# A change to a kernel

A Trainium2 kernel in Tile. Each change is traced through the code before it is run; then its result is given, and at the end why.

## The inputs

From the reference program:

~~~python
D_MODEL = 1024
BATCH = 1
SEQ = 1024
DEPTH = 2
GRID_W = 64
CTX_LEN = 256
N_MIXERS = 2
RET_HEADS = 4
RET_QK_DIM = D_MODEL // RET_HEADS
RET_V_DIM = 2 * D_MODEL // RET_HEADS
RET_CHUNK = 128
DECAY_EXP_FWD = 5.0
DECAY_EXP_BWD = 5.5
ROPE_BASE = 10000.0
CONV_WIDTH = 3
FFN_HIDDEN = -(-8 * D_MODEL // (3 * 256)) * 256
N_RET_LAYERS = (DEPTH + N_MIXERS - 1) // N_MIXERS
N_CONV_LAYERS = DEPTH // N_MIXERS
EPS = 1e-6
kernel_name = "hybrid_retention_shortconv_dit"
_drawn_inputs = setup_inputs
def setup_inputs(seed: int = 0) -> dict:
    key = jax.random.key(seed)
    ks = jax.random.split(key, 20)
    D, F = D_MODEL, FFN_HIDDEN
    nrm = jax.random.normal
    f32 = jnp.float32
    return {
        "x": nrm(ks[0], (BATCH, SEQ, D), f32),
        "c": nrm(ks[1], (BATCH, D), f32),
        "ctx": nrm(ks[2], (BATCH, CTX_LEN, D), f32),
        "c_ctx": nrm(ks[3], (D,), f32),
        "ada_w": nrm(ks[4], (DEPTH, D, 6 * D), f32) * (0.5 * D ** -0.5),
        "ada_b": nrm(ks[5], (DEPTH, 6 * D), f32) * 0.02,
        "norm_mix": 1.0 + 0.02 * nrm(ks[6], (DEPTH, D), f32),
        "norm_ffn": 1.0 + 0.02 * nrm(ks[7], (DEPTH, D), f32),
        "ret_w_qkvg": nrm(ks[8], (N_RET_LAYERS, D, 6 * D), f32) * D ** -0.5,
        "ret_w_o": nrm(ks[9], (N_RET_LAYERS, 2 * D, D), f32) * (2 * D) ** -0.5,
        "conv_w_in": nrm(ks[10], (N_CONV_LAYERS, D, 3 * D), f32) * D ** -0.5,
        "conv_w": nrm(ks[11], (N_CONV_LAYERS, CONV_WIDTH, D), f32) * CONV_WIDTH ** -0.5,
        "conv_w_out": nrm(ks[12], (N_CONV_LAYERS, D, D), f32) * D ** -0.5,
        "ffn_w1": nrm(ks[13], (DEPTH, D, F), f32) * D ** -0.5,
        "ffn_w3": nrm(ks[14], (DEPTH, D, F), f32) * D ** -0.5,
        "ffn_w2": nrm(ks[15], (DEPTH, F, D), f32) * F ** -0.5,
        "final_norm": 1.0 + 0.02 * nrm(ks[16], (D,), f32),
    }
def setup_inputs(seed=0):
    import zlib
    import numpy as np
    out = dict(_drawn_inputs(seed))
    spreads = {}
    factors = {'norm_mix': 3.885, 'norm_ffn': 6.457, 'final_norm': 2.85}
    for name, (base, spread) in spreads.items():
        noise = np.random.default_rng([zlib.crc32(name.encode()), seed]).standard_normal(out[name].shape)
        drawn = base * np.exp(spread * noise) if base else spread * noise
        out[name] = __import__('jax').numpy.asarray(drawn.astype(out[name].dtype))
    for name, factor in factors.items():
        out[name] = (out[name] * factor).astype(out[name].dtype)
    return out
~~~

## The kernel

This version passes the check below. Parts that the changes do not touch are left out, as marked.

~~~python
from collections import deque
from contextlib import ExitStack
import numpy as np
import concourse.bass as bass
import concourse.tile as tile
from concourse import mybir
from concourse._compat import with_exitstack
from concourse.masks import make_identity
F32 = mybir.dt.float32
F32R = mybir.dt.float32r
I32 = mybir.dt.int32
AF = mybir.ActivationFunctionType
ALU = mybir.AluOpType
P = 128
D = 1024
T = 1024
CTX = 256
TB = 512
NTB = T // TB
KT = D // P
HEADS = 4
DK = 256
DV = 512
NCH = T // P
NCX = CTX // P
FH = 2816
FT = FH // P
EPS = 1e-6
OT = HEADS * DV // P
ADA = ((0, 2), (0, 4), (0, 3), (0, 5), (1, 1), (1, 0), (1, 2), (1, 4), (1, 3), (1, 5))
C_ADAB = 0
C_NMIX = 96
C_NFFN = 112
C_FIN = 128
C_CONV = 136
N_COLS = 160
N_UNITS = 38
N_EXTRA = 6
N_TILES = 12
W_AHEAD = 8
G_AHEAD = 3
ADA_EARLY = 42
ADA_AT = 36
@with_exitstack
def hybrid_kernel(ctx: ExitStack, tc: tile.TileContext, a: dict):
    nc = tc.nc
    const = ctx.enter_context(tc.tile_pool(name="const", bufs=1))
    up = ctx.enter_context(tc.tile_pool(name="up", bufs=N_UNITS))
    tp = ctx.enter_context(tc.tile_pool(name="tp", bufs=N_TILES))
    sm = ctx.enter_context(tc.tile_pool(name="sm", bufs=4))
    dr = ctx.enter_context(tc.tile_pool(name="dr", bufs=1, space=bass.MemoryType.DRAM))
    pp = ctx.enter_context(
        tc.tile_pool(name="pp", bufs=8, space=bass.MemoryType.PSUM, reuse_waits="tile")
    )
    def unit():
        return up.tile([P, 2, 512], F32R, tag="u", name="u")
    def raw():
        return up.tile([P, 1024], F32, tag="u", name="raw")
    def ttile():
        return tp.tile([P, 512], F32, tag="t", name="tt")
    first_phase = ExitStack()
    extra = {"e": first_phase.enter_context(tc.tile_pool(name="ep", bufs=N_EXTRA))}
    def raw2():
        return extra["e"].tile([P, 1024], F32, tag="e", name="raw2")
    def next_phase():
        first_phase.close()
        extra["l"] = ctx.enter_context(tc.tile_pool(name="lp", bufs=2 * N_EXTRA))
    def ttile2():
        return extra["l"].tile([P, 512], F32, tag="l", name="t2")
    def bank():
        return pp.tile([P, 512], F32, tag="p", name="ps")
    def in_order(dst, src):
        tc.keep_in_program_order(nc.sync.dma_start(dst, src))
    cc = const.tile([P, KT, 2], F32, name="cc")
    in_order(cc, a["cc"])
    cols = const.tile([P, N_COLS], F32, name="cols")
    in_order(cols, a["cols"])
    sc = const.tile([P, KT, 2], F32, name="sc")
    nc.scalar.activation(sc, cc, AF.Silu)
    sc4 = const.tile([P, KT, 4], F32R, name="sc4")
    nc.scalar.copy(sc4[:, :, :2], sc)
    nc.vector.tensor_sub(sc4[:, :, 2:], sc, sc4[:, :, :2].bitcast(F32))
    ident = const.tile([P, P], F32, name="ident")
    make_identity(nc, ident)
    ones = const.tile([P, P], F32, name="ones")
    nc.vector.memset(ones, 1.0)
    hooks = deque()
    def nothing():
        pass
    def unit_done(n=1):
        for _ in range(n):
            if hooks:
                work = hooks.popleft()
                work()
                if work is nothing:
                    return
    def flush():
        while hooks:
            hooks.popleft()()
    def split(dst_hi, dst_lo, src, negative=False):
        if negative:
            nc.scalar.activation(dst_hi, src, AF.Copy, scale=-1.0)
            nc.vector.scalar_tensor_tensor(
                dst_lo, src, -1.0, dst_hi.bitcast(F32), op0=ALU.mult, op1=ALU.subtract
            )
        else:
            nc.scalar.copy(dst_hi, src)
            nc.vector.tensor_sub(dst_lo, src, dst_hi.bitcast(F32))
    def mm3(ps, w_hi, w_lo, x_hi, x_lo, first, last, group=True):
        kw = {} if group else {"skip_group_check": True}
        nc.tensor.matmul(ps, w_hi, x_lo, start=first, stop=False, **kw)
        nc.tensor.matmul(ps, w_lo, x_hi, start=False, stop=False, **kw)
        nc.tensor.matmul(ps, w_hi, x_hi, start=False, stop=last, **kw)
    def rsqrt(dst, v, n):
        s = sm.tile([P, 8], I32, tag="rs_i", name="rs_i")
# ... lines 116 to 121 left out
        for _ in range(3):
            u = sm.tile([P, 8], F32, tag="rs_u", name="rs_u")
# ... lines 124 to 129 left out
            )
    def to_scale(s, gain):
        nc.vector.scalar_tensor_tensor(s, s, 1.0, gain, op0=ALU.add, op1=ALU.mult)
    mods = {k: const.tile([P, KT], F32, name=f"ada_{k[0]}_{k[1]}") for k in ADA}
    gains = {(0, 4): C_NFFN, (1, 1): C_NMIX + 8, (1, 4): C_NFFN + 8}
    c_row = const.tile([P, D], F32, name="c_row")
    ada_w, ada_sums = {}, {}
    def ada_load(t):
        if t < ADA_EARLY:
            r = raw()
            ada_w[t] = [r[:, :512], r[:, 512:]]
            (in_order if t < 2 else nc.sync.dma_start)(r, a["ada_t"][t])
        elif t < len(ADA) * KT:
            ada_w[t] = [ttile2(), ttile2()]
            for e in range(2):
                nc.sync.dma_start(ada_w[t][e], a["ada_t"][t][:, e * 512 : (e + 1) * 512])
    def ada_start():
        in_order(c_row, a["c_row"].to_broadcast([P, D]))
        nc.scalar.activation(c_row, c_row, AF.Silu)
        ada_load(0)
        ada_load(1)
    def ada_next():
        if not ada_w:
            return
        t = min(ada_w)
        if not ADA_EARLY - 2 <= t < ADA_EARLY:
            ada_load(t + 2)
        w = ada_w.pop(t)
        (i, n), ct = ADA[t // KT], t % KT
        if ct == 0:
            ada_sums[i, n] = sm.tile([P, 2, KT], F32, tag="ada", name="ada")
        sums = ada_sums[i, n]
        for e in range(2):
            k = slice(e * 512, (e + 1) * 512)
            nc.vector.scalar_tensor_tensor(
                w[e], w[e], 1.0, c_row[:, k], op0=ALU.mult, op1=ALU.mult,
                accum_out=sums[:, e, ct : ct + 1],
            )
        if ct == KT - 1:
            out = mods[i, n]
            o = C_ADAB + i * 48 + n * 8
            nc.vector.tensor_add(out, sums[:, 0], sums[:, 1])
            nc.vector.tensor_add(out, out, cols[:, o : o + KT])
            if (i, n) in gains:
                to_scale(out, cols[:, gains[i, n] : gains[i, n] + KT])
    def until(ready):
        while not ready():
            hooks.popleft()()
    def urgent(work):
        hooks.extendleft(reversed(work))
    def ada_loads(b):
        raws = [raw() for _ in range(4)]
        for q, r in enumerate(raws):
            in_order(r, a["ada_w"][b, :, q * 1024 : (q + 1) * 1024])
        return raws
    def ada_half(raws, whole=(3,)):
        pieces = []
        for q, r in enumerate(raws):
            if q in whole:
                pieces.append((r,))
                continue
            hi, lo = (unit().rearrange("p e x -> p (e x)") for _ in range(2))
            nc.scalar.copy(hi, r)
            nc.vector.tensor_sub(lo, r, hi.bitcast(F32))
            pieces.append((hi, lo))
        def products():
            ps = bank()
            for q, w in enumerate(pieces):
                for e in range(2):
                    kt, k = 2 * q + e, slice(e * 512, (e + 1) * 512)
                    for z, m in enumerate(w):
                        lhs, n = (sc[:, kt], 2) if len(w) == 1 else (sc4[:, kt], 4)
                        nc.tensor.matmul(
                            ps[:n], lhs, m[:, k], start=kt == 0 and z == 0, stop=kt == KT - 1,
                            skip_group_check=True,
                        )
            return ps
        return products
    def ada_turn(ps, out, b):
        row, cps = ttile(), bank()
        nc.scalar.copy(row[:4], ps[:4])
        for n in range(4):
            nc.tensor.transpose(
                cps[:, 4 * n : 4 * n + 4], row[:4, n * P : (n + 1) * P], ident[:4, :4]
            )
        v = cps[:, :16].rearrange("p (k v) -> p k v", v=4)
        o = C_ADAB + b * 4
        nc.vector.tensor_tensor(
            out, v[:, :, :2], cols[:, o : o + 4].unsqueeze(2).to_broadcast([P, 4, 2]), op=ALU.add
        )
        nc.vector.tensor_tensor(out, out, v[:, :, 2:], op=ALU.add)
    def sq_add(acc, h, first, n=512, eng=nc.vector):
        s = acc if first else ttile()
        ins = nc.scalar.activation(s[:, :n], h, AF.Square)
        if eng is nc.gpsimd:
            tc.keep_in_program_order(ins)
        if not first:
            eng.tensor_tensor(acc[:, :n], acc[:, :n], s[:, :n], op=ALU.add)
    def rstd(acc, nb, ps):
        for j in range(nb):
            nc.tensor.matmul(
                ps[:, j : j + 1], acc[:, j * P : (j + 1) * P], ones[:, 0:1],
                start=True, stop=True,
            )
        v = sm.tile([P, 8], F32, tag="rs_v", name="rs_v")
        nc.vector.tensor_scalar(
            v[:, :nb], ps[:, :nb], 1.0 / D, EPS, op0=ALU.mult, op1=ALU.add
        )
        y = sm.tile([P, 8], F32, tag="rs_y", name="rs_y")
        rsqrt(y[:, :nb], v[:, :nb], nb)
        return y
    def rstd_diag(acc, n):
        nb = n // P
        y = rstd(acc, nb, bank())
        dg = ttile()
        for j in range(nb):
            nc.vector.tensor_scalar(
                dg[:, j * P : (j + 1) * P], ident, y[:, j : j + 1], None, op0=ALU.mult
            )
        return dg
    def spread(dg, n):
        rb = bank()
        nc.tensor.matmul(rb[:, :n], ones, dg[:, :n], start=True, stop=True)
        return rb
    def grouped(steps, n):
        def run(i):
            for step in steps[i : i + n]:
                step()
        return [lambda i=i: run(i) for i in range(0, len(steps), n)]
    def in_parts(src):
        u = unit()
        split(u[:, 0], u[:, 1], src)
        return u
    S_X = {1: (0, 0), 2: (1, 0), 3: (1, 1)}
    S_ALL = range(1, 8)
    S_AHEAD = 4
    def x_parts(xc, n, kt, t):
        u = unit()
        split(u[:, 0], u[:, 1], t)
        xc[n][kt] = u
    def x_sums(xc, b, kt):
        x11, x12, x21, x22 = (b[kt + 4 * i, j] for i in range(2) for j in range(2))
        def step(n, dst, p, q):
            nc.vector.tensor_sub(dst, p, q)
            x_parts(xc, n, kt, dst)
        def seven():
            nc.vector.tensor_sub(x21, x21, x12)
            step(7, x12, x12, x11)
# ... lines 278 to 283 left out
    S_BATCH = (1, 2, 5, 6, 7, 3, 4)
    def winograd(xc, blocks, alloc=raw, order=(0, 1), also=nothing, batch=0):
        seq = [(p, n) for n in S_BATCH for p in range(batch)]
        steady = len(seq)
# ... lines 288 to 291 left out
        raws, ws = {}, {}
        def load(p, j):
            if p < len(blocks):
                r = alloc()
                src = blocks[p][0]
                nc.sync.dma_start(r, src[:, j * 1024 : (j + 1) * 1024])
                if p < batch and j:
                    nc.gpsimd.dma_start(r[:, :512], src[:, 1536:], accum_op=ALU.add)
                raws[p] = [*raws.get(p, ()), r[:, :512], r[:, 512:]]
        def loads_with(i):
            p, n = seq[i]
            if i < steady:
                if n == 2:
                    load(p, 1)
                if n == 4 and p < 2:
                    load(batch, p)
                return
            if n == (1 if alloc is raw else 5):
                load(p + 1, 0)
            if n == 5:
                load(p + 1, 1)
# ... lines 313 to 332 left out
        def loads():
            load(0, 0)
            if not batch:
                load(0, 1)
            for p in range(1, batch):
                load(p, 0)
# ... lines 339 to 341 left out
        )
    def winograd_products(xc, blocks, tail, seq, ws, weight, order, also, steady):
        banks, m = {}, {}
        for i, (p, n) in enumerate(seq):
# ... lines 346 to 374 left out
            if n == 4:
                consume(1, order[0], ps, False)
            if n == 3:
                t = m.pop((p, 6))
                nc.vector.tensor_add(t, t, ps)
                consume(0, order[1], t, True)
            also()
            unit_done(2 if i < steady and n in (1, 2) else 1)
    def spilled(name, *counts, shape=(P, 512)):
        if not counts:
            return dr.tile(list(shape), F32, name=name)
        return [spilled(f"{name}_{i}", *counts[1:], shape=shape) for i in range(counts[0])]
    def parts_d(name, *counts):
        return spilled(name, *counts, shape=(P, 2, 512))
    def store_parts(dst, src, own):
        hi, lo = ttile().bitcast(F32R), (src if own else ttile()).bitcast(F32R)
        nc.scalar.copy(hi, src)
        nc.vector.tensor_sub(lo, src, hi.bitcast(F32))
        nc.gpsimd.dma_start(dst[:, 0], hi.bitcast(F32))
        nc.gpsimd.dma_start(dst[:, 1], lo.bitcast(F32))
    q_d = parts_d("q_d", HEADS, 2, NTB)
    k_d = spilled("k_d", HEADS, (NCH + NCX) // 2)
# ... lines 397 to 399 left out
    vp_d = parts_d("vp_d", HEADS // 2, NCH)
    og_d = spilled("og_d", HEADS, NTB, shape=(P, 4, 512))
    os_d = spilled("os_d", 4, HEADS // 2, shape=(P, 4, 512))
    x_d = spilled("x_d", 7, FT // 2)
    h_d = spilled("h_d", KT, NTB)
    def piece(src):
        out = []
        for e in range(2):
            r = raw2()
            in_order(r, src[:, e * 1024 : (e + 1) * 1024])
            out += [r[:, :512], r[:, 512:]]
        return out
    ct = [ttile() for _ in range(KT // 2)]
    for t, src in zip(ct, a["cxT"]):
        nc.scalar.dma_start(t, src)
    ch = [ct[kt // 2][:, (kt % 2) * CTX : (kt % 2 + 1) * CTX] for kt in range(KT)]
    acc = ttile()
    sh1 = const.tile([P, KT, 2], F32, name="sh1")
    s1 = const.tile([P, KT, 2], F32, name="s1")
    blocks = [ada_loads(2), ada_loads(3)]
    scale = [ada_half(blocks[0])]
    for k2, t in enumerate(ct):
        if k2 == 0:
            nc.scalar.activation(acc, t, AF.Square)
        else:
            sq_add(acc, t, False)
    nc.vector.tensor_add(acc[:, :CTX], acc[:, :CTX], acc[:, CTX:])
    scale.append(ada_half(blocks[1]))
    ada_turn(scale[0](), s1[:, :4], 2)
    box = {"dg": rstd_diag(acc, CTX)}
    ctx_blocks = [a["w_kc"][0, j] for j in range(2)]
    ctx_blocks += [a["w_v"][h // 2, h % 2] for h in range(HEADS)]
    ctx_seq = [(b, e) for e in range(2) for b in range(2)]
    ctx_seq += [(b, e) for b in range(2, len(ctx_blocks)) for e in range(2)]
    c_raws, c_ws, ac = {}, {}, {}
    def ctx_load(n):
        if n < len(ctx_seq):
            b, e = ctx_seq[n]
            c_raws[n] = piece(ctx_blocks[b][e])
    def ctx_weight(n, k):
        if n < len(ctx_seq):
            c_ws[n, k] = in_parts(c_raws[n][k])
    def ctx_tokens(kts):
        for kt in kts:
            if kt % 2 == 0:
                box["x"] = unit()
            h = ch[kt]
            ac[kt] = box["x"][:, :, (kt % 2) * CTX : (kt % 2 + 1) * CTX]
            sh = sh1[:, kt, 1:2]
            nc.scalar.activation(ac[kt][:, 0], h, AF.Identity, bias=sh)
            nc.vector.scalar_tensor_tensor(
                ac[kt][:, 1], h, sh, ac[kt][:, 0].bitcast(F32), op0=ALU.add, op1=ALU.subtract
            )
    ctx_load(0)
    blocks = [ada_loads(0), ada_loads(1)]
    shift = [ada_half(blocks[0])]
    ada_turn(scale[1](), s1[:, 4:], 3)
    to_scale(s1, cols[:, C_NMIX : C_NMIX + 8].unsqueeze(2).to_broadcast([P, KT, 2]))
    rb = spread(box["dg"], CTX)
    for kt, h in enumerate(ch):
        nc.vector.scalar_tensor_tensor(
            h, h, s1[:, kt, 1:2], rb[:, :CTX], op0=ALU.mult, op1=ALU.mult
        )
    for k in range(4):
        ctx_weight(0, k)
    ctx_load(1)
    ctx_load(2)
    ada_turn(shift[0](), sh1[:, :4], 0)
    ctx_tokens(range(4))
    shift.append(ada_half(blocks[1], ()))
    xr = [raw() for _ in range(KT)]
    xt = {(kt, tb): xr[kt][:, tb * TB : (tb + 1) * TB] for kt in range(KT) for tb in range(NTB)}
    xc = {n: {} for n in S_ALL}
    def load_x(tb):
        for kt in range(KT):
            in_order(xt[kt, tb], a["xT"][kt, tb])
    def x_hooks(tb):
        box = {}
        def sq(k2):
            if k2 == 0:
                box["acc"] = ttile()
            for kt in (2 * k2, 2 * k2 + 1):
                sq_add(box["acc"], xt[kt, tb], kt == 0, TB, nc.gpsimd)
        def diag():
            box["dg"] = rstd_diag(box["acc"], TB)
        def mod(k2):
            if k2 == 0:
                box["rb"] = spread(box["dg"], TB)
            for kt in (2 * k2, 2 * k2 + 1):
                h = xt[kt, tb]
                nc.vector.scalar_tensor_tensor(
                    h, h, s1[:, kt, 0:1], box["rb"], op0=ALU.mult, op1=ALU.mult
                )
                nc.scalar.activation(h, h, AF.Identity, bias=sh1[:, kt, 0:1])
        return (
            [lambda k2=k2: sq(k2) for k2 in range(4)],
            [nothing, diag, nothing, nothing] + [lambda k2=k2: mod(k2) for k2 in range(4)],
        )
    x_made = {}
    def x_operand(n, kt):
        if n in S_X:
            i, j = S_X[n]
            x_parts(xc, n, kt, xt[kt + 4 * i, j])
            return
        if kt not in x_made:
            x_made[kt] = x_sums(xc, xt, kt)
        x_made[kt][n]()
    def operand_hooks(n):
        return [lambda kt=kt: x_operand(n, kt) for kt in range(4)]
    kdec = const.tile([P, HEADS, NCH + NCX, 2], F32, name="kdec")
    nc.scalar.dma_start(kdec, a["kdec"])
    odec = const.tile([P, HEADS, 2], F32, name="odec")
# ... lines 512 to 518 left out
    ss = [sm.tile([P, NCH], F32, name=f"ss{h}", bufs=1) for h in range(HEADS)]
    ys = [sm.tile([P, NCH], F32, name=f"ys{h}", bufs=1) for h in range(HEADS)]
    def chunk(n, d):
        return NCH + n if n < NCX else (n - NCX if d == 0 else NCH + NCX - 1 - n)
    def get(key, src):
        if key not in loaded:
            t = ttile2() if key[0] in roomy else ttile()
            nc.sync.dma_start(t, src)
            loaded[key] = t
    def load_update(h, n, d, keys=True):
        c = chunk(n, d)
        if keys:
            get(("k", h, c // 2, d), k_d[h][c // 2])
        if h < 2 or c >= NCH:
            get(("v", h, c), v_d[h][c])
    def load_read(h, n, d):
        if d == 0:
            load_update(h, n, d, False)
    def value(h, c):
        if (h, c) not in vs:
            v = loaded["v", h, c]
            t = unit()
            nc.scalar.copy(t[:, 0], v)
            nc.gpsimd.tensor_sub(t[:, 1], v, t[:, 0].bitcast(F32))
            vs[h, c] = t
    def prepare_update(h, n, d):
        c = chunk(n, d)
        k = loaded["k", h, c // 2, d][:, (c % 2) * DK : (c % 2 + 1) * DK]
        kd = kdec[:, h, c, d : d + 1]
        pool, tag = (up, "u") if h == 0 and n <= NCX else (tp, "t")
        t = pool.tile([P, 2, DK], F32R, tag=tag, name="kh")
        nc.scalar.activation(t[:, 0], k, AF.Copy, scale=kd)
        nc.vector.scalar_tensor_tensor(
            t[:, 1], k, kd, t[:, 0].bitcast(F32), op0=ALU.mult, op1=ALU.subtract
        )
        kh[h, n, d] = t
        value(h, c)
    def prepare_read(h, n, d):
        if d == 0:
            value(h, chunk(n, d))
    def load_parts(src):
        t = unit()
        nc.sync.dma_start(t.bitcast(F32), src)
        return t
    def load_value(h, n, d):
        c = chunk(n, d)
        if h >= 2 and c < NCH and (h, c) not in vs:
            vs[h, c] = load_parts(vp_d[h - 2][c])
    def load_queries(h, n, d):
        c = chunk(n, d)
        if (h, c // 4) not in qh:
            qh[h, c // 4] = [load_parts(q_d[h][m][c // 4]) for m in range(2)]
        if d == 0:
            load_value(h, n, d)
            if (h, c // 4) not in sh:
                sh[h, c // 4] = load_parts(s_d[h][c // 4])
# ... lines 575 to 617 left out
        nc.scalar.activation(sq, o, AF.Square, accum_out=ss[h][:, c : c + 1])
    def rms(h):
        vv = sm.tile([P, 8], F32, tag="rs_v", name="rs_v")
        nc.vector.tensor_scalar(vv, ss[h], 1.0 / DV, EPS, op0=ALU.mult, op1=ALU.add)
        rsqrt(ys[h], vv, NCH)
    def gate(h, c):
        if c < NCH:
            gt = ttile()
            nc.sync.dma_start(gt, g_d[h][c])
            gates[h, c] = gt
# ... lines 628 to 641 left out
    def o_finish():
        while o_late:
            o_late.pop()()
# ... lines 645 to 653 left out
        def part(*k):
            return o_parts[p, *k, c4 // 2]
        def store(dst, src):
            if c4 % 2:
                nc.gpsimd.dma_start(dst[:, c4 - 1 : c4 + 1].rearrange("p c x -> p (c x)"), src)
# ... lines 659 to 676 left out
    for h in range(HEADS):
        for n in range(NCX, steps):
            if n < steps - 1:
                nxt = [(h, n)]
            else:
                nxt = [(h + 1, m) for m in range(NCX)] if h + 1 < HEADS else []
            seq.append(((h, n), nxt))
    def ahead(i, on_read, on_update, d):
        if i < len(seq):
            if seq[i][0] is not None:
                on_read(*seq[i][0], d)
            for u in seq[i][1]:
                on_update(*u, d)
    roomy = ["v", "k"]
    def start():
        for i in range(3):
            for d in range(2):
                ahead(i, load_read, load_update, d)
        for d in range(2):
            ahead(0, prepare_read, prepare_update, d)
        roomy.remove("k")
    def ctx_out(b, t, ps):
        out = ttile()
        nc.scalar.copy(out, ps)
        if b >= 2:
            nc.scalar.dma_start(v_d[b - 2][NCH + t], out)
            return
        for e in range(2):
            nc.scalar.dma_start(
                k_d[2 * b + e][NCH // 2][:, t * DK : (t + 1) * DK], out[:, e * DK : (e + 1) * DK]
            )
    def ctx_layer(tail):
        load_x(0)
        for k in range(4):
            ctx_weight(1, k)
        ps, turn = {}, []
        for n, (b, e) in enumerate(ctx_seq):
            if e == 0:
                ps[b] = [bank() for _ in range(NCX)]
            if n == len(ctx_seq) - 2:
                urgent(tail)
            if n == 1:
                turn.append(shift[1]())
            ctx_load(n + 3)
            if n == 1:
                load_x(1)
            for k in range(4):
                if n == 1 and k == 2:
                    ada_turn(turn[0], sh1[:, 4:], 1)
                    ctx_tokens(range(4, KT))
                ctx_weight(n + 2, k)
                w, kt = c_ws.pop((n, k)), 4 * e + k
                for t in range(NCX):
                    x = ac[kt][:, :, t * P : (t + 1) * P]
                    mm3(
                        ps[b][t], x[:, 0], x[:, 1], w[:, 0], w[:, 1],
                        kt == 0, kt == KT - 1, False,
                    )
                if k % 2 == 1:
                    unit_done(2 if n > 3 and k == 1 else 1)
            if e:
                for t in range(NCX):
                    ctx_out(b, t, ps[b][t])
    T_ORDER = (2, 1, 5, 6, 7, 4, 3)
    T_PIECE = {2: ("12",), 1: ("11",), 5: ("21", "22")}
    def by_tokens(blocks):
        seq = [(p, n) for p in range(len(blocks)) for n in T_ORDER]
        raws, ws = {}, {}
        def load_piece(p, name):
            raws[p, name] = piece(blocks[p][0][int(name[0]) - 1, int(name[1]) - 1])
        def load(i):
            if i < len(seq):
                p, n = seq[i]
                for name in T_PIECE.get(n, ()):
                    load_piece(p, name)
            if 2 <= i < len(seq) + 2 and seq[i - 2][1] == 6:
                load_piece(seq[i - 2][0], "12")
        def weight(i, kt):
            if i < len(seq):
                p, n = seq[i]
                wa, wb, wc, wd = (
                    raws[p, k][kt] if (p, k) in raws else None for k in ("11", "12", "21", "22")
                )
                src = {1: wa, 2: wb, 3: wb, 4: wd, 5: wc, 6: wc}.get(n)
# ... lines 761 to 770 left out
        def loads():
            load(0)
            load(1)
        ahead = [loads] + [lambda kt=kt: weight(0, kt) for kt in range(4)]
        return ahead, lambda at={}: by_tokens_products(blocks, seq, ws, load, weight, at)
    def by_tokens_products(blocks, seq, ws, load, weight, at):
        banks, m = {}, {}
        for i, (p, n) in enumerate(seq):
# ... lines 779 to 784 left out
            for t in range(4):
# ... lines 786 to 811 left out
                if t % 2:
                    blocks[p][2]()
    def turned(h, c0, k2):
        ps = bank()
        for e in range(2):
            for m in range(2):
                o = e * DK + m * P
                nc.tensor.transpose(ps[:, o : o + P], k2[m][:, e * P : (e + 1) * P], ident)
        t = ttile()
        nc.scalar.copy(t, ps)
        nc.scalar.dma_start(k_d[h][c0 // 2], t)
    def scores(h, tb, qs, ks):
        ps = bank()
# ... lines 825 to 838 left out
    def load_rope():
        rope["t"] = [raw(), raw()]
        for e in range(2):
            nc.scalar.dma_start(rope["t"][e], a["rope"][:, e])
        mask_t = ttile()
        nc.scalar.dma_start(mask_t, a["mask"])
        rope["mask"] = mask_t.rearrange("p (h i) -> p h i", h=HEADS)
    def rotary(alloc, done):
        early = {}
        def consume(j, tb, ps, own):
# ... lines 849 to 859 left out
            nc.vector.tensor_tensor(out[1], ps, cos if j else sin, op=ALU.mult)
            def sums():
                if j:
                    nc.vector.tensor_sub(out[0], out[0], c)
                else:
                    nc.vector.tensor_sub(out[0], c, out[0])
                nc.vector.tensor_add(out[1], out[1], x)
                done(tb, out)
            urgent([nothing, sums])
        return consume
    def head_blocks(h):
        qs = {}
        def queries(tb, out):
            qs[tb] = out
            for m in range(2):
                store_parts(q_d[h][m][tb], out[m], False)
        def keys(tb, ks):
            def both():
                for e in range(2):
                    turned(h, tb * 4 + e * 2, [k[:, e * 2 * P : (e + 1) * 2 * P] for k in ks])
            hooks.extend([lambda: scores(h, tb, qs[tb], ks), both])
        return [
            (a["w_q"][h], rotary(raw2, queries)),
            (a["w_k"][h], rotary(raw, keys)),
        ]
    def valued(p):
        def consume(j, c, ps, own):
            if p:
                store_parts(vp_d[j][c], ps, own)
                return
            t = ps
            if not own:
                t = ttile()
                nc.scalar.copy(t, ps)
            nc.scalar.dma_start(v_d[j][c], t)
        return consume
    def gated(p):
        def consume(j, c, ps, own):
            t = ps if own else ttile()
            nc.scalar.activation(t, ps, AF.Silu)
            nc.scalar.dma_start(g_d[2 * p + j][c], t)
        return consume
    (sq0, mod0), (sq1, mod1) = x_hooks(0), x_hooks(1)
    hooks.extend([nothing] * 3 + sq0 + mod0)
    for f, g in zip(sq1, operand_hooks(2)):
        hooks.extend([f, g])
    hooks.extend(operand_hooks(1) + mod1)
    for n in T_ORDER[2:]:
        hooks.extend(operand_hooks(n))
    v_ahead, v_products = by_tokens(
        [(a["w_v"][p], valued(p), ada_next if p else nothing) for p in range(2)]
    )
    qk_ahead, qk_products = winograd(
        xc, [x for h in range(HEADS) for x in head_blocks(h)], raw2
    )
    g_ahead, g_products = by_tokens([(a["w_g"][p], gated(p), ada_next) for p in range(2)])
    last = 2 * len(T_ORDER) - 1
    def close():
        next_phase()
        start()
    ctx_layer(v_ahead)
    hooks.append(ada_start)
    v_products({last - 1: load_rope, last: lambda: urgent(qk_ahead)})
    mask = rope["mask"]
    qk_products(S_AHEAD + 1, lambda: urgent(g_ahead))
    rope.clear()
    g_products({last: close})
    H = {}
    D_OUT = {1: (0, 0), 5: (1, 1), 6: (0, 1), 3: (0, 1), 7: (1, 1), 2: (0, 0), 4: (1, 0)}
    D_AHEAD = 3
    TOKENS = slice(0, TB)
    LATER = slice(0, TB // 2), slice(TB // 2, TB)
    D_LOADS = 3
    D_FIRST = (1, 5, 6)
    def down(src, nh, w, gate, residual, order, consume, then=(), last=False):
        seq = [(n, i) for n in (1, 5, 6, 3, 7, 4, 2) for i in range(nh)]
        wr, ws, xl, xs, accs = {}, {}, {}, {}, {}
        def w_load(k, half):
            if k not in wr:
                wr[k] = raw()
            c = slice(half * 512, (half + 1) * 512)
            nc.sync.dma_start(wr[k][:, c], w[k][:, c])
        def w_add(i):
            nc.gpsimd.dma_start(wr[i][:, 512:], w[nh + i][:, 512:], accum_op=ALU.add)
        loaded = [0]
        def x_loads(end, must=False):
            while loaded[0] < min(end, len(seq)):
                m = loaded[0]
# ... lines 948 to 975 left out
        def load_h():
            for kt in range(4, KT):
                H[kt, order[0]] = ttile2()
                nc.sync.dma_start(H[kt, order[0]], residual(kt, order[0]))
        def update(n, kt, tb, ps, t):
            g = gate[:, kt : kt + 1]
            if n in D_FIRST:
                h = H[kt, tb] = ttile() if n == 1 else ttile2()
                nc.scalar.activation(h, ps, AF.Copy, scale=g)
                nc.gpsimd.dma_start(h, residual(kt, tb), accum_op=ALU.add)
            else:
                h, ps = H[kt, tb][:, t], ps[:, t]
                nc.vector.scalar_tensor_tensor(h, ps, g, h, op0=ALU.mult, op1=ALU.add)
        def norm_steps(tb):
            box = {}
            def diag():
                box["dg"] = rstd_diag(accs[tb], TB)
            def bank_of(i, step):
                if i == 0:
                    box["rb"] = spread(box["dg"], TB)
                step(box["rb"])
            return [diag, nothing] + [lambda i=i, f=f: bank_of(i, f) for i, f in enumerate(consume(tb))]
        def complete(kt, tb, t):
            h = H[kt, tb]
            if tb not in accs:
                accs[tb] = ttile()
                nc.scalar.activation(accs[tb], h, AF.Square)
            else:
                sq_add(accs[tb][:, t], h[:, t], False, t.stop - t.start)
            if not last:
                nc.scalar.dma_start(h_d[kt][tb], h)
        ahead = [lambda i=i: w_load(i, 0) for i in range(nh)]
        ahead[3:3] = [lambda: x_loads(D_LOADS)]
        ahead += [lambda m=m: operands(m) for m in range(D_AHEAD)]
        def step(ps, c, w, x, t, first, end):
            k = slice(c * P, (c + 1) * P)
            mm3(ps[:, t], w[:, 0, k], w[:, 1, k], x[:, 0, t], x[:, 1, t], first, end, False)
        def run():
            banks, kept = {}, []
            def finished(n, c, ps, t):
                j, r = D_OUT[n]
                kt, tb = 4 * j + c, order[r]
                update(n, kt, tb, ps, t)
                if n in (3, 7, 2, 4):
                    complete(kt, tb, t)
                if last and n in (2, 4):
                    result_tile(kt, t)
# ... lines 1023 to 1083 left out
    def h_of(kt, tb):
        return h_d[kt][tb]
    def x_steps(n_pairs):
        parts, have = {}, set()
        def put(n, pr, t):
            (nc.scalar if n < 4 else nc.gpsimd).dma_start(x_d[n - 1][pr], t)
            have.add((n, pr))
# ... lines 1091 to 1097 left out
                def one():
                    nc.vector.tensor_sub(x12, x12, x11)
                    put(5, pr, x12)
                    t2.append(ttile2())
                    nc.vector.tensor_sub(t2[0], x22, x12)
                    put(6, pr, t2[0])
                def two():
                    nc.vector.tensor_sub(x11, t2[0], x11)
                    put(7, pr, x11)
                    t4.append(ttile2())
                    nc.vector.tensor_sub(t4[0], x21, t2[0])
                    put(4, pr, t4[0])
                hooks.extend([nothing] * (4 if pr == 0 else 0) + [one, two])
        return take, lambda n, pr: x_d[n - 1][pr] if (n, pr) in have else None
    def modulator(up, s, sh):
        xc, _, _, order = up
        box = {}
        def one(kt, tb, rb):
            i, j = kt // 4, order.index(tb)
            h, k = H[kt, tb], slice(kt, kt + 1)
            nc.vector.scalar_tensor_tensor(h, h, s[:, k], rb, op0=ALU.mult, op1=ALU.mult)
            if i == j:
                nc.scalar.activation(h, h, AF.Identity, bias=sh[:, k])
            else:
                nc.scalar.activation(h, h, AF.Identity, bias=box["sh"][:, k], scale=-1.0)
            if (i, j) != (0, 1):
                x_parts(xc, {(0, 0): 1, (1, 0): 2, (1, 1): 3}[i, j], kt % 4, h)
        def steps(tb):
            if not box:
                box["sh"] = sm.tile([P, KT], F32, tag="nsh", name="nsh", bufs=2)
                nc.vector.tensor_scalar(box["sh"], sh, -1.0, None, op0=ALU.mult)
            return [lambda rb, kt=kt: one(kt, tb, rb) for kt in range(KT)]
        return steps
    def up_layer(blocks, batch, order, also=nothing):
        xc = {n: {} for n in S_ALL}
        ahead, products = winograd(xc, blocks, raw, order, also, batch)
# ... lines 1134 to 1137 left out
            def add(dst, src):
                for d, t in zip(dst, src):
                    nc.gpsimd.dma_start(d, t, accum_op=ALU.add)
            def operands(n, x):
                return [lambda kt=kt: x_parts(xc, n, kt, x[kt]) for kt in range(4)]
# ... lines 1143 to 1154 left out
    def ffn(i, order):
        sv = {}
        take, src = x_steps(FT // 2)
        def pair(pr):
            def act(j, tb, ps, own):
                t = ps if own else ttile()
                nc.scalar.activation(t, ps, AF.Silu)
                sv[pr, j, tb] = t
            def mul(j, tb, ps, own):
                t = sv.pop((pr, j, tb))
                nc.vector.tensor_tensor(t, t, ps, op=ALU.mult)
                take(pr, j, order.index(tb), t)
            return [(a["w1"][i, pr], act), (a["w3"][i, pr], mul)]
        count = iter(range(10**6))
        def also():
            n = next(count)
            if i == 0 and n == ADA_AT:
                ada_load(ADA_EARLY)
                ada_load(ADA_EARLY + 1)
            elif n > ADA_AT and n % 3 == 0:
                ada_next()
        blocks = [x for pr in range(FT // 2) for x in pair(pr)]
        return up_layer(blocks, 4, order, also), src
    def ffn_down(i, up, src, consume, then=(), last=False):
        ahead, run = down(
            src, FT // 2, a["w2"][i], mods[i, 5], h_of, up[3], consume, then, last
        )
        up[2](grouped(ahead, 3))
        run()
    def result(tb):
        def one(kt, rb):
            t = ttile()
            nc.vector.scalar_tensor_tensor(
                t, H[kt, tb], cols[:, C_FIN + kt : C_FIN + kt + 1], rb,
                op0=ALU.mult, op1=ALU.mult,
            )
            nc.sync.dma_start(a["outT"][kt * P : (kt + 1) * P], t)
        return [lambda rb, kt=kt: one(kt, rb) for kt in range(KT)]
    r_banks = {}
    half = KT // 2
    def result_turn(kt, t):
        for tt in range(t.start // P, t.stop // P):
            k = tt, kt // half
            if k not in r_banks:
                r_banks[k] = bank()
            o = kt % half * P
            nc.tensor.transpose(
                r_banks[k][:, o : o + P], H[kt, 1][:, tt * P : (tt + 1) * P], ident
            )
    def result_tile(kt, t):
        h = H[kt, 1][:, t]
        nc.scalar.activation(h, h, AF.Copy, scale=cols[:, C_FIN + kt : C_FIN + kt + 1])
    def result_norm(acc, t):
        return rstd(acc[:, t], (t.stop - t.start) // P, bank())
    def result_end(y, t):
        t0 = t.start // P
        for e in (1, 0):
            for tt in range(t0, t.stop // P):
                r = ttile()
                ps, f = r_banks.pop((tt, e)), y[:, tt - t0 : tt - t0 + 1]
                if tt % 2:
                    nc.scalar.activation(r, ps, AF.Copy, scale=f)
                else:
                    nc.vector.tensor_scalar(r, ps, f, None, op0=ALU.mult)
                nc.sync.dma_start(a["out"][tt * P : (tt + 1) * P, e * 512 : (e + 1) * 512], r)
    def conv_tap(k, ft):
        o = C_CONV + k * 8 + ft
        return cols[:, o : o + 1]
    cx = {}
    def conv_blocks(pr):
        def gates_c(j, tb, ps, own):
            t = ps
            if not own:
                t = ttile()
                nc.scalar.copy(t, ps)
            cx[pr, j, tb] = t
        def gated_x(j, tb, ps, own):
            t = cx[pr, j, tb]
            nc.vector.tensor_tensor(t, t, ps, op=ALU.mult)
            gated.add((j, tb))
        held, gated = {}, set()
        def conv(j, tb, ps, own):
            held[j, tb] = ps
            for k in [k for k in held if {(k[0], 0), (k[0], 1)} <= gated]:
                conv_one(*k, held.pop(k))
# ... lines 1240 to 1263 left out
    def o_src(n, i):
        p, b = i // 4, i % 4
        k, tb = S_X.get(n, (0 if n == 5 else 1, 0))
        if 2 * p + k not in o_ready:
            return None
        src = og_d[2 * p + k][tb] if n in S_X else os_d[{5: 0, 6: 1, 7: 2, 4: 3}[n]][p]
        return src[:, :, b * P : (b + 1) * P]
# ... lines 1271 to 1274 left out
    for i, (r, _) in enumerate(seq):
# ... lines 1276 to 1312 left out
    scale = DK**-0.5
# ... lines 1314 to 1333 left out
def _blocks(w, nk):
    return w.reshape(nk, P, -1, 2, P).transpose(2, 1, 3, 0, 4).reshape(-1, P, nk * 256)
def _col(v):
    return v.reshape(-1, KT, P).transpose(2, 0, 1).reshape(P, -1)
def _layout(i):
# ... lines 1339 to 1341 left out
    wk = [w[:, D + h * DK : D + (h + 1) * DK][:, perm] for h in range(HEADS)]
    def pieces(x):
        x = x.reshape(2, 4, P, -1, 2, 512).transpose(3, 4, 0, 2, 1, 5)
        return x.reshape(-1, 2, 2, P, 2048)
    def rows(w):
        return w.reshape(-1, P, w.shape[-1])
    def paired(w):
        x = w.reshape(D, 2, -1, P).transpose(0, 2, 1, 3).reshape(D, -1)
        return _blocks(x, KT)
# ... lines 1351 to 1379 left out
def kernel(**inputs):
# ... lines 1381 to 1385 left out
    for name, v in given.items():
        arrays[f"in_{name}"] = v
        aps[name] = nc.dram_tensor(
            f"in_{name}", v.shape, mybir.dt.from_np(v.dtype), kind="ExternalInput"
        ).ap()
    aps["outT"] = nc.dram_tensor("out_T", (D, TB), F32, kind="ExternalOutput").ap()
    aps["out"] = nc.dram_tensor("out", (T - TB, D), F32, kind="ExternalOutput").ap()
# ... lines 1393 to 1398 left out
~~~

## The check

Each version is built for the chip and then run in the instruction-level simulator with its race detector on. The run must end, and the outputs must be finite and agree with the reference within bounds. A version can fail by a data race, a semaphore race, a deadlock, NaN or inf, wrong values, a read of memory that it has not written, or a refusal by the build. The simulator fills memory that was never written with NaN and refuses most reads of bytes that still belong to an earlier tile. Tile gives a tile its slot at its first write; tiles of one tag take their slots in the order in which the code first writes them, while other ready work may be reordered; a deadlock over slots is found when the kernel is built.

## Change 1, to the kernel above

~~~diff
--- before.py
+++ after.py
@@ -69,12 +69,23 @@
         return extra["l"].tile([P, 512], F32, tag="l", name="t2")
     def bank():
         return pp.tile([P, 512], F32, tag="p", name="ps")
+    def in_written_order(first):
+        behind = mybir.DependencyInfo(mybir.DependencyClass.NoSync, mybir.DependencyReason.DATA)
+        last = {}
+        for ins in nc.cur_bb.bb.instructions[first:]:
+            if ins.engine in last:
+                tc.add_manual_dep(ins, last[ins.engine], behind, reason="in_written_order")
+            last[ins.engine] = ins.name
     def in_order(dst, src):
         tc.keep_in_program_order(nc.sync.dma_start(dst, src))
+    begin = len(nc.cur_bb.bb.instructions)
     cc = const.tile([P, KT, 2], F32, name="cc")
-    in_order(cc, a["cc"])
+    nc.sync.dma_start(cc, a["cc"])
+    ct = [ttile() for _ in range(KT // 2)]
+    for t, src in zip(ct, a["cxT"]):
+        nc.sync.dma_start(t, src)
     cols = const.tile([P, N_COLS], F32, name="cols")
-    in_order(cols, a["cols"])
+    nc.sync.dma_start(cols, a["cols"])
     sc = const.tile([P, KT, 2], F32, name="sc")
     nc.scalar.activation(sc, cc, AF.Silu)
     sc4 = const.tile([P, KT, 4], F32R, name="sc4")
@@ -180,34 +191,30 @@
     def ada_loads(b):
         raws = [raw() for _ in range(4)]
         for q, r in enumerate(raws):
-            in_order(r, a["ada_w"][b, :, q * 1024 : (q + 1) * 1024])
+            nc.sync.dma_start(r, a["ada_w"][b, :, q * 1024 : (q + 1) * 1024])
         return raws
-    def ada_half(raws, whole=(3,)):
-        pieces = []
-        for q, r in enumerate(raws):
-            if q in whole:
-                pieces.append((r,))
-                continue
-            hi, lo = (unit().rearrange("p e x -> p (e x)") for _ in range(2))
-            nc.scalar.copy(hi, r)
-            nc.vector.tensor_sub(lo, r, hi.bitcast(F32))
-            pieces.append((hi, lo))
+    def ada_piece(ps, r, q, whole):
+        if whole:
+            parts = (r,)
+        else:
+            parts = [unit().rearrange("p e x -> p (e x)") for _ in range(2)]
+            split(*parts, r)
         def products():
-            ps = bank()
-            for q, w in enumerate(pieces):
-                for e in range(2):
-                    kt, k = 2 * q + e, slice(e * 512, (e + 1) * 512)
-                    for z, m in enumerate(w):
-                        lhs, n = (sc[:, kt], 2) if len(w) == 1 else (sc4[:, kt], 4)
-                        nc.tensor.matmul(
-                            ps[:n], lhs, m[:, k], start=kt == 0 and z == 0, stop=kt == KT - 1,
-                            skip_group_check=True,
-                        )
-            return ps
+            for e in range(2):
+                kt, k = 2 * q + e, slice(e * 512, (e + 1) * 512)
+                for z, m in enumerate(parts):
+                    lhs, n = (sc[:, kt], 2) if whole else (sc4[:, kt], 4)
+                    nc.tensor.matmul(
+                        ps[:n], lhs, m[:, k], start=q == 0 and e == 0 and z == 0,
+                        stop=kt == KT - 1, skip_group_check=True,
+                    )
         return products
-    def ada_turn(ps, out, b):
-        row, cps = ttile(), bank()
+    def ada_row(ps):
+        row = ttile()
         nc.scalar.copy(row[:4], ps[:4])
+        return row
+    def ada_turn(row, out, b):
+        cps = bank()
         for n in range(4):
             nc.tensor.transpose(
                 cps[:, 4 * n : 4 * n + 4], row[:4, n * P : (n + 1) * P], ident[:4, :4]
@@ -406,27 +413,12 @@
         out = []
         for e in range(2):
             r = raw2()
-            in_order(r, src[:, e * 1024 : (e + 1) * 1024])
+            nc.sync.dma_start(r, src[:, e * 1024 : (e + 1) * 1024])
             out += [r[:, :512], r[:, 512:]]
         return out
-    ct = [ttile() for _ in range(KT // 2)]
-    for t, src in zip(ct, a["cxT"]):
-        nc.scalar.dma_start(t, src)
     ch = [ct[kt // 2][:, (kt % 2) * CTX : (kt % 2 + 1) * CTX] for kt in range(KT)]
-    acc = ttile()
     sh1 = const.tile([P, KT, 2], F32, name="sh1")
     s1 = const.tile([P, KT, 2], F32, name="s1")
-    blocks = [ada_loads(2), ada_loads(3)]
-    scale = [ada_half(blocks[0])]
-    for k2, t in enumerate(ct):
-        if k2 == 0:
-            nc.scalar.activation(acc, t, AF.Square)
-        else:
-            sq_add(acc, t, False)
-    nc.vector.tensor_add(acc[:, :CTX], acc[:, :CTX], acc[:, CTX:])
-    scale.append(ada_half(blocks[1]))
-    ada_turn(scale[0](), s1[:, :4], 2)
-    box = {"dg": rstd_diag(acc, CTX)}
     ctx_blocks = [a["w_kc"][0, j] for j in range(2)]
     ctx_blocks += [a["w_v"][h // 2, h % 2] for h in range(HEADS)]
     ctx_seq = [(b, e) for e in range(2) for b in range(2)]
@@ -439,40 +431,68 @@
     def ctx_weight(n, k):
         if n < len(ctx_seq):
             c_ws[n, k] = in_parts(c_raws[n][k])
+    blocks = {b: ada_loads(b) for b in (2, 3, 0)}
+    ctx_load(0)
+    blocks[1] = ada_loads(1)
+    ctx_load(1)
+    ctx_load(2)
+    acc = ttile()
+    nc.scalar.activation(acc, ct[0], AF.Square)
+    for t in ct[1:]:
+        sq_add(acc, t, False)
+    nc.vector.tensor_add(acc[:, :CTX], acc[:, :CTX], acc[:, CTX:])
+    dg = rstd_diag(acc, CTX)
+    def ctx_scaled(kts):
+        to_scale(
+            s1[:, kts], cols[:, C_NMIX : C_NMIX + 8][:, kts].unsqueeze(2).to_broadcast([P, 4, 2])
+        )
+        for kt in range(KT)[kts]:
+            h = ch[kt]
+            nc.vector.scalar_tensor_tensor(
+                h, h, s1[:, kt, 1:2], rb[:, :CTX], op0=ALU.mult, op1=ALU.mult
+            )
     def ctx_tokens(kts):
-        for kt in kts:
+        for kt in range(KT)[kts]:
             if kt % 2 == 0:
-                box["x"] = unit()
+                x = unit()
             h = ch[kt]
-            ac[kt] = box["x"][:, :, (kt % 2) * CTX : (kt % 2 + 1) * CTX]
+            ac[kt] = x[:, :, (kt % 2) * CTX : (kt % 2 + 1) * CTX]
             sh = sh1[:, kt, 1:2]
             nc.scalar.activation(ac[kt][:, 0], h, AF.Identity, bias=sh)
             nc.vector.scalar_tensor_tensor(
                 ac[kt][:, 1], h, sh, ac[kt][:, 0].bitcast(F32), op0=ALU.add, op1=ALU.subtract
             )
-    ctx_load(0)
-    blocks = [ada_loads(0), ada_loads(1)]
-    shift = [ada_half(blocks[0])]
-    ada_turn(scale[1](), s1[:, 4:], 3)
-    to_scale(s1, cols[:, C_NMIX : C_NMIX + 8].unsqueeze(2).to_broadcast([P, KT, 2]))
-    rb = spread(box["dg"], CTX)
-    for kt, h in enumerate(ch):
-        nc.vector.scalar_tensor_tensor(
-            h, h, s1[:, kt, 1:2], rb[:, :CTX], op0=ALU.mult, op1=ALU.mult
-        )
-    for k in range(4):
-        ctx_weight(0, k)
-    ctx_load(1)
-    ctx_load(2)
-    ada_turn(shift[0](), sh1[:, :4], 0)
-    ctx_tokens(range(4))
-    shift.append(ada_half(blocks[1], ()))
+    low, high = slice(0, 4), slice(4, 8)
+    sums = {b: bank() for b in (2, 3)}
+    def ada_block(b, between=nothing):
+        for q in range(4):
+            ada_piece(sums[b], blocks[b][q], q, q == 0)()
+            if q == 0:
+                between()
+    ada_block(2)
+    rb = spread(dg, CTX)
+    row = ada_row(sums[2])
+    ada_block(3, lambda: ada_turn(row, s1[:, low], 2))
+    sums[0] = bank()
+    ctx_scaled(low)
+    def second():
+        ada_turn(ada_row(sums[3]), s1[:, high], 3)
+    ada_block(0, second)
+    ctx_weight(0, 0)
+    ctx_weight(0, 1)
+    ada_turn(ada_row(sums[0]), sh1[:, low], 0)
+    ctx_tokens(low)
+    ctx_weight(0, 2)
+    ctx_weight(0, 3)
+    sums[1] = bank()
+    shift = [ada_piece(sums[1], r, q, False) for q, r in enumerate(blocks[1])]
+    ctx_scaled(high)
     xr = [raw() for _ in range(KT)]
     xt = {(kt, tb): xr[kt][:, tb * TB : (tb + 1) * TB] for kt in range(KT) for tb in range(NTB)}
     xc = {n: {} for n in S_ALL}
     def load_x(tb):
         for kt in range(KT):
-            in_order(xt[kt, tb], a["xT"][kt, tb])
+            nc.sync.dma_start(xt[kt, tb], a["xT"][kt, tb])
     def x_hooks(tb):
         box = {}
         def sq(k2):
@@ -706,24 +726,28 @@
                 k_d[2 * b + e][NCH // 2][:, t * DK : (t + 1) * DK], out[:, e * DK : (e + 1) * DK]
             )
     def ctx_layer(tail):
-        load_x(0)
         for k in range(4):
             ctx_weight(1, k)
-        ps, turn = {}, []
+        load_x(0)
+        ps, row = {}, []
         for n, (b, e) in enumerate(ctx_seq):
             if e == 0:
                 ps[b] = [bank() for _ in range(NCX)]
             if n == len(ctx_seq) - 2:
                 urgent(tail)
             if n == 1:
-                turn.append(shift[1]())
+                for products in shift:
+                    products()
+                row.append(ada_row(sums[1]))
             ctx_load(n + 3)
             if n == 1:
                 load_x(1)
+            if n == 4:
+                in_written_order(begin)
             for k in range(4):
                 if n == 1 and k == 2:
-                    ada_turn(turn[0], sh1[:, 4:], 1)
-                    ctx_tokens(range(4, KT))
+                    ada_turn(row[0], sh1[:, high], 1)
+                    ctx_tokens(high)
                 ctx_weight(n + 2, k)
                 w, kt = c_ws.pop((n, k)), 4 * e + k
                 for t in range(NCX):
@@ -900,7 +924,7 @@
             nc.scalar.dma_start(g_d[2 * p + j][c], t)
         return consume
     (sq0, mod0), (sq1, mod1) = x_hooks(0), x_hooks(1)
-    hooks.extend([nothing] * 3 + sq0 + mod0)
+    hooks.extend([nothing] * 4 + sq0 + mod0)
     for f, g in zip(sq1, operand_hooks(2)):
         hooks.extend([f, g])
     hooks.extend(operand_hooks(1) + mod1)
~~~

### Trace

1. Hunks in order.
- Hunk 1: adds `in_written_order` (NoSync edge from each instruction to the previous one on its engine, from `begin`); `cc` and `cols` loads become plain; the four `ct` loads (tag "t") move up, onto the sync queue.
- Hunk 2: `ada_half` becomes `ada_piece` (bank passed in, `whole` a flag, `start` on q=e=z=0); `ada_row` is split out of `ada_turn`.
- Hunk 3: `piece` loads (tag "e") become plain; the old scale block goes.
- Hunk 4: all 16 ada loads (tag "u") and `ctx_load(0..2)` come first; `ada_block` calls with `whole = q == 0`; banks `sums[2,3,0,1]` (tag "p"); `ctx_scaled` by halves; `load_x` plain.
- Hunk 5: `load_x(0)` moves after `ctx_weight(1,k)`; `shift` products run at n=1; `in_written_order(begin)` at n=4.
- Hunk 6: one more `nothing` hook.

2. Which PSUM partitions does each matmul of `ada_block(2)` write? Bank `sums[2]`, output `ps[:n]`, 512 columns.
- q=0 is whole, so `parts = (r,)` and `lhs, n = (sc[:, kt], 2)`. For e=0, kt=0, `start=True`, output `ps[:2]`: partitions 0 and 1 are overwritten. For e=1, kt=1, no start, `ps[:2]` again, added.
- q=1 is split, so `lhs, n = (sc4[:, kt], 4)`. For kt=2, z=0, `start` is False, output `ps[:4]`. This is the first write of partitions 2 and 3.
- q=2 and q=3 (kt 4 to 7) add into `ps[:4]`, with `stop` at kt=7.

In the passing code `whole=(3,)`: q=0 was split, so the starting matmul wrote `ps[:4]`, and the 2-row matmuls came last, at kt 6 and 7. The change reverses that: the starting matmul covers 2 rows.

3. Does the kt=2 matmul overwrite partitions 2 and 3, or add to them? The Trainium skill's page "PSUM — Partial Sum Buffer" states that a starting matmul clears the written-bits, not the data, over the bank and the quadrants it writes. It also states that on trn2 the bit acts as one per 32-partition quadrant and column. Any matmul write sets it for the whole quadrant, so the inactive partitions keep old data with the bit set, and a later non-starting matmul adds onto that stale data.

Applied here: after kt=0 the bits of columns 0 to 511 are set for partitions 0 to 31, while partitions 2 and 3 hold their earlier contents. The kt=2 matmul therefore accumulates there. No line between `sums = {b: bank() for b in (2, 3)}` and that matmul zeroes the bank, and `skip_group_check=True` turns off the group check at build.

4. What do partitions 2 and 3 of `sums[2]` hold? First writes of tag "p" in code order:
- the `rstd` bank in `rstd_diag(acc, CTX)` (first);
- `sums[2]` (second);
- `rb` (third);
- `sums[3]` (fourth);
- `cps` for b=2 (fifth);
- `sums[0]` (sixth);
- `cps` for b=3 (seventh);
- `cps` for b=0 (eighth).

With `bufs=8`, `sums[2]` is the second bank handed out. Even if it took the freed `rstd` bank, only columns 0 and 1 of that were written (`ps[:, j : j + 1]`, nb=2). The remaining bytes were never written and hold the NaN fill. The accumulate at kt=2 thus adds onto unwritten bytes.

5. Are those rows consumed? `ada_row` runs `nc.scalar.copy(row[:4], ps[:4])`. `ada_turn` transposes `row[:4, ...]` into `cps`, and `nc.vector.tensor_tensor(out, out, v[:, :, 2:], op=ALU.add)` adds rows 2 and 3 (the low part of `sc`) into `s1[:, low]`. From there `ctx_scaled(low)` and `mod` multiply context and tokens by `s1`, so NaN spreads to every later product. `ada_block(3)` and `ada_block(0)` repeat the pattern into `s1[:, high]` and `sh1[:, low]`. Block 1 uses `whole=False` throughout, its start writes `ps[:4]`, and it is sound.

6. Do the units of tag "u" fit in 38 slots? The 16 ada raws are written first. Block 2 splits q=1,2,3 into 6 units whose products follow at once, which holds at most 22 and frees block 2. Blocks 3 and 0 do likewise with fewer raws. Then come `ctx_weight(0,*)` 4 units, `ctx_tokens(low)` 2, and `shift` 8 units (its 4 raws free after the split): 14 held. `ctx_weight(1,*)` makes 18 and `load_x(0)` makes 26. At n=0, `ctx_weight(2,k)` adds one while `c_ws[0,k]` frees one. At n=1 the 8 shift units free before `ctx_tokens(high)` takes 2. The peak stays near 27, below 38.

7. Can the written-order chain block on tag "e" (6 slots)? `ctx_load(0..2)` takes 2 `raw2` each, 6 in all. `ctx_load(3)` at n=0 needs the slots of piece 0, freed by `ctx_weight(0,0..3)`, written earlier. `ctx_load(4)` at n=1 needs piece 1, freed at the head of `ctx_layer`. `ctx_load(5)` needs piece 2, split during n=0. Each wait points backward in the code, so no cycle forms.

8. Do the banks fit? At n=0 `ps[0]` holds 2. At n=1 come `sums[1]` (first written here), `ps[1]` 2, and `cps`: 6 at most. `rb` was last read in `ctx_scaled(high)`, before the layer. Earlier, `rb`, `sums[3]`, `sums[0]` and one `cps` are live together: 4. Both stay within 8.

9. Are the moved reads fed?
- `ctx_scaled(low)` follows `ada_turn(row, s1[:, low], 2)`, run as `between` in block 3.
- `ctx_scaled(high)` follows `second`.
- `s1[:, kts]` is [P,4,2] and matches `to_broadcast([P, 4, 2])`.
- `sh1[:, high]` is written at n=1, k=2.
- `unit_done` fires twice per n. A `nothing` takes one call each, so n=0 and n=1 consume the four; `sq0` runs at n=2,3 and `mod` later, after `sh1[:, high]` exists.
- `ac[4..7]` are first read at n=2 (`ctx_seq[2] = (0,1)`).
- `x` in `ctx_tokens` is set at kt 0 and 4, both even.

Every read has its writer earlier in the code.

10. `in_written_order` edges all point to an earlier instruction on the same engine and remove no data dependency. The plain DMAs into pool tiles remain tracked by Tile. The whole piece pairs `sc` with `r`, both F32; `split(*parts, r)` writes F32R parts read with F32R `sc4`. The operand types are matched.

11. Weighing. Slots, banks and ordering close in steps 6 to 10. The fault of steps 2 to 5 holds on every schedule: the first ada block starts its group on 2 partitions, then accumulates on 4. The simulator follows the written-bits and fills unwritten memory with NaN, so the expected first sign is NaN in rows 2 and 3 of `sums[2]`, carried into `s1`. A report of the accumulate as a read of unwritten PSUM ranks second. A pass would need bits kept per element, against step 3.

Verdict before the run: it produces NaN or inf (chance of passing: 20 in 100).

### Result

The version read memory that it had not written, or went out of bounds.

~~~text
RuntimeError: Attempt to read data for psum tensor ps_433 (id: 2) accessed memory that's partially uninitialized
~~~

## Trying a fix

Steps 2 to 5 found this fault. The uninitialized bytes in `ps_433` (id: 2) are partitions 2 and 3 of an `ada_block` bank, started on two rows and then accumulated on four. The first piece must start on `ps[:4]`, so the whole piece belongs last.

~~~diff
--- before.py
+++ after.py
@@ -467,5 +467,5 @@
     def ada_block(b, between=nothing):
         for q in range(4):
-            ada_piece(sums[b], blocks[b][q], q, q == 0)()
+            ada_piece(sums[b], blocks[b][q], q, q == 3)()
             if q == 0:
                 between()
~~~

The start at q=0 now writes `ps[:4]`, covering every row that `ada_row` copies; the two-row products add onto written data, as in the passing kernel. Each block still splits three pieces into six units, so the bound of 22 stays, and the banks are unchanged. `between` still runs after q=0. The remaining risk is a race or wrong value in the new ordering that the early stop hid. Chance of passing: 86 in 100.

The patched version passed the check.

The pass bears out that the start left out rows that later products add to; the patched version was not run on a chip. The patch cures the fault and adds no ordering line. It gives up one part of the change: the piece used without a split no longer comes first, so the first product waits for a split. The cause's "are partitions 2 and 3" is an inference, as the message names no partition. No other printed place needs mending.

## Why change 1 failed

The rule comes from the Trainium skill's page "PSUM — Partial Sum Buffer": a matmul write sets the written-bit for its columns on the whole 32-partition quadrant, so a later non-starting matmul adds onto partitions that the start left out. Before the change `whole=(3,)` protected these lines, since the starting matmul was a split one and wrote `ps[:4]`.

By that page a chip raises no error. It would add stale PSUM into rows that `ada_turn` sums through `v[:, :, 2:]`, wrong unless those bytes hold zero (not run).

The trace in hindsight. The forecast was right about the failure and its cause but wrong about its form: it expected NaN, and the run stopped on an unwritten read. Steps 2 to 4 decided the cause. Step 11's "the expected first sign is NaN in rows 2 and 3 of `sums[2]`" did not come about: the run gave the outcome that the step ranked second. The spread of NaN in step 5 was not run. Step 3's "turns off the group check at build" was a guess about the builder. The failing version was built, which bears out steps 6 to 8 in that there was no deadlock over slots. The patched version, which keeps the `in_written_order` lines of step 10, passed, and no second fault showed.

To carry over. When matmuls of different output heights share one PSUM accumulation group and their order changes, check that the starting matmul writes every partition that later ones add to, or that the partitions it leaves out were set to zero first.
